# A change to a kernel

A Trainium2 kernel in Tile for eight cores. Each change is traced through the code before it is run; then its result is given, and at the end why.

## The inputs

From the reference program:

~~~python
D_MODEL = 1024
BATCH = 1
SEQ = 512
DEPTH = 2
GRID_W = 64
CTX_LEN = 256
N_MIXERS = 2
N_HEADS = 16
N_KV_HEADS = 4
HEAD_DIM = 64
GROUP = N_HEADS // N_KV_HEADS
Q_WIDTH = N_HEADS * HEAD_DIM
KV_WIDTH = N_KV_HEADS * HEAD_DIM
WINDOW = 128
BLOCK = 128
SPAN = BLOCK + 2 * WINDOW
ROPE_BASE = 10000.0
AXIS_DIM = HEAD_DIM // 2
FOURIER_GROUPS = 4
FOURIER_GROUP_CH = D_MODEL // FOURIER_GROUPS
D_FF = 2816
N_MOD = 9
LN_EPS = 1e-5
ALPHA = (2.0 * DEPTH) ** 0.25
BETA = (8.0 * DEPTH) ** -0.25
NEG_INF = -1e30
N_ATTN_LAYERS = (DEPTH + N_MIXERS - 1) // N_MIXERS
N_FOURIER_LAYERS = (DEPTH + N_MIXERS - 2) // N_MIXERS
kernel_name = "hybrid_window_sink_gqa_fnet_macaron_deepnorm"
_drawn_inputs = setup_float32
def setup_float32(seed: int = 0) -> dict:
    key = jax.random.key(0)
    ks = jax.random.split(key, 16)
    def nrm(k, shape, s):
        return jax.random.normal(k, shape, jnp.float32) * s
    qkv_w = Q_WIDTH + 2 * KV_WIDTH
    return {
        "x": nrm(ks[0], (BATCH, SEQ, D_MODEL), 1.0),
        "c": nrm(ks[1], (BATCH, D_MODEL), 1.0),
        "ctx": nrm(ks[2], (BATCH, CTX_LEN, D_MODEL), 1.0),
        "c_ctx": nrm(ks[3], (D_MODEL,), 1.0),
        "mod_w": nrm(ks[4], (DEPTH, D_MODEL, N_MOD * D_MODEL), D_MODEL ** -0.5),
        "mod_b": nrm(ks[5], (DEPTH, N_MOD * D_MODEL), 0.02),
        "ln_g": 1.0 + nrm(ks[6], (DEPTH, 3, D_MODEL), 0.02),
        "ln_b": nrm(ks[7], (DEPTH, 3, D_MODEL), 0.02),
        "ffn_wi": nrm(ks[8], (DEPTH, 2, D_MODEL, 2 * D_FF), D_MODEL ** -0.5),
        "ffn_wo": nrm(ks[9], (DEPTH, 2, D_FF, D_MODEL), BETA * D_FF ** -0.5),
        "attn_wqkv": nrm(ks[10], (N_ATTN_LAYERS, D_MODEL, qkv_w), D_MODEL ** -0.5),
        "attn_bqkv": nrm(ks[11], (N_ATTN_LAYERS, qkv_w), 0.02),
        "attn_wo": nrm(ks[12], (N_ATTN_LAYERS, Q_WIDTH, D_MODEL), BETA * Q_WIDTH ** -0.5),
        "attn_sink": nrm(ks[13], (N_ATTN_LAYERS, N_HEADS), 1.0),
        "fourier_wo": nrm(ks[14], (N_FOURIER_LAYERS, D_MODEL, D_MODEL), BETA * D_MODEL ** -0.5),
    }
def setup_float32(seed=0):
    import zlib
    import numpy as np
    out = dict(_drawn_inputs(seed))
    spreads = {}
    factors = {'mod_b': 4.112, 'attn_bqkv': 8.0, 'attn_sink': 8.0}
    for name, (base, spread) in spreads.items():
        noise = np.random.default_rng([zlib.crc32(name.encode()), seed]).standard_normal(out[name].shape)
        drawn = base * np.exp(spread * noise) if base else spread * noise
        out[name] = __import__('jax').numpy.asarray(drawn.astype(out[name].dtype))
    for name, factor in factors.items():
        out[name] = (out[name] * factor).astype(out[name].dtype)
    return out
def setup_inputs():
    return {k: jnp.asarray(v).astype(jnp.bfloat16) for k, v in setup_float32(0).items()}
~~~

## The kernel

This version passes the check below. Parts that the changes do not touch are left out, as marked.

~~~python
import math
import ml_dtypes
import numpy as np
import concourse.bass as bass
import concourse.tile as tile
from concourse import mybir
BF = mybir.dt.bfloat16
F32 = mybir.dt.float32
I32 = mybir.dt.int32
ACT = mybir.ActivationFunctionType
ALU = mybir.AluOpType
AX = mybir.AxisListType
ENG = mybir.EngineType
GROUPS = [list(range(8))]
CORES = ("core_a", "core_b", "hbm")
# ... lines 16 to 18 left out
FJ = [(0, 128), (128, 128), (256, 96)]
def input_shard_spec():
    return {
        "c": (None, CORES),
# ... lines 23 to 30 stand in the diff
    ident = np.eye(128, dtype=np.float32)
    row, col = np.arange(128)[:, None], np.arange(128)[None, :]
    upper = np.where(col > row, NEG, 0.0)
    lower = np.where(col < row, NEG, 0.0)
# ... lines 35 to 61 left out
    csl = np.stack([np.cos(a512), -np.sin(a512)], 0) / math.sqrt(512.0)
    csl = csl.reshape(2, 4, 128, 512).transpose(2, 0, 1, 3).reshape(128, 4096).astype(bf)
    return small, rope, csg, csl
def kernel(tc, ins, outs):
# ... lines 66 to 73 left out
    pending = []
    def pump(inst, n=1):
        for _ in range(n):
            if not pending:
                return
            for d in pending.pop(0)():
                tc.add_manual_dep(
                    d.ins, inst.ins.name,
                    mybir.DependencyInfo(mybir.DependencyClass.Sync, mybir.DependencyReason.DATA),
                    reason="spread the loads",
                )
    with (
        tc.sbuf_pool(name="const", bufs=1) as cp,
        tc.sbuf_pool(name="wts", bufs=2) as wp,
        tc.sbuf_pool(name="work", bufs=2) as wk,
        tc.psum_pool(name="psum", bufs=1) as pp,
    ):
        def mm_bank(shape, dt=F32):
# ... lines 92 to 109 stand in the diff
        ):
            sems = list(col.sems)
            def exchange(dst, src, **kw):
                sem = sems.pop(0)
                inc = col.remote_dma_broadcast_einops(dst, src, remote_sem=sem, **kw)
# ... lines 115 to 123 stand in the diff
            m_lo = small[:, 256:384]
            sel = [small[:, 384:512], small[:, 512:640]]
            x_raw = cp.tile([128, 6, 1024], BF, name="x_raw", tag="x_raw")
            vec_raw = cp.tile([96, 3, 128], BF, name="vec_raw")
            nc.sync.dma_start(out=small[:, 0:128], in_=small_d[:, 0:128])
            nc.sync.dma_start(out=x_raw[:, 4, :], in_=ins["ctx"][0, 0:128])
            nc.sync.dma_start(out=x_raw[:, 5, :], in_=ins["ctx"][0, 128:256])
            nc.sync.dma_start(out=vec_raw[0:72, 0, :], in_=ins["mod_b"][0, :].rearrange("(k p) -> k p", p=128))
            pid = nc.sync.partition_id()
            wi_t, wo_t = {}, {}
            def load_ffn(k, l, i):
                si = ins["ffn_wi"][l, i].rearrange("(c p) f -> p c f", p=128)
                so = ins["ffn_wo"][l, i]
# ... lines 137 to 141 left out
                def wo(j0, j1):
                    if k not in wo_t:
                        wo_t[k] = wp.tile([128, 3, 1024], BF, name="wo")
# ... lines 145 to 150 left out
                return parts, [lambda j=j: wo(j, j + 1) for j in range(3)]
            ls_i, ls_o = load_ffn(0, 0, 0)
            def load_mod(l, c0, c1):
                return [nc.sync.dma_start(out=modw[:, c0:c1], in_=ins["mod_w"][l, :, c0:c1])]
            wqkv = cp.tile([128, 8, 256], BF, name="wqkv")
            wsrc = ins["attn_wqkv"][0].rearrange("(c p) f -> p c f", p=128)
# ... lines 157 to 165 stand in the diff
                if not csl_box:
                    csl_box.append(cp.tile([128, 2, 4, 512], BF, name="csl", tag="x_raw"))
                return [nc.sync.dma_start(out=csl_box[0][:, i].rearrange("p b l -> p (b l)"),
                                          in_=csl_d[:, i * 2048:(i + 1) * 2048])]
            def load_attn_small():
                return [
                    nc.sync.dma_start(out=small[:, 128:640], in_=small_d[:, 128:640]),
                    nc.sync.dma_start(out=bqkv[:, 0:1], in_=ab[bass.ds(pid * 128, 128)].unsqueeze(1)),
                    nc.sync.dma_start(out=bqkv[0:64, 1:2], in_=ab[bass.ds((pid // 2) * 64 + 1024, 64)].unsqueeze(1)),
                    nc.sync.dma_start(out=bqkv[64:128, 1:2], in_=ab[bass.ds((pid // 2) * 64 + 1280, 64)].unsqueeze(1)),
                    nc.sync.dma_start(out=sink_b[:], in_=ins["attn_sink"][0:1, bass.ds(pid * 2, 2)].to_broadcast([128, 2])),
                    nc.sync.dma_start(out=rope[:], in_=rope_d[:, :]),
                ]
            def load_kv():
# ... lines 180 to 182 left out
                ]
            def load_q():
                return [nc.sync.dma_start(out=wqkv[:, :, 0:128], in_=wsrc[:, :, bass.ds(pid * 128, 128)])]
# ... lines 186 to 193 stand in the diff
            nc.scalar.activation(sc[:], cc[:], ACT.Silu)
            vecs = cp.tile([128, 3, 96], F32, name="vecs")
            def vec_T(i, rows):
                ps = misc_bank([128, 128], BF)
                nc.tensor.transpose(ps[:, 0:rows], vec_raw[0:rows, i, :], ident[0:rows, 0:rows])
                nc.vector.tensor_copy(vecs[:, i, 0:rows], ps[:, 0:rows])
            modv = [cp.tile([128, 72, 2], F32, name="modv0"), cp.tile([128, 72, 1], F32, name="modv1")]
            def mods_send(l, k0, k1, rx, nv):
                nk = k1 - k0
                ps = misc_bank([128, nk * nv])
                for k in range(nk):
                    nc.tensor.matmul(ps[:, k * nv:(k + 1) * nv], modw[:, (k0 + k) * 128:(k0 + k + 1) * 128],
                                     sc[:, 0:nv], start=True, stop=True)
                tx = cp.tile([128, nk * nv], F32, name=f"mod_tx{l}_{k0}")
                cpy = nc.vector.tensor_copy(tx[:], ps[:])
                exchange(rx[:], tx[:], repeat="R p f -> S p R f")
                return cpy
            def mods_recv(l, k0, k1, rx, nv):
                nk = k1 - k0
                dst = modv[l][:, k0:k1, :]
                red = wk.tile([128, nk * nv], F32, name="mod_red")
                nc.vector.tensor_reduce(red[:], rx[:].rearrange("p r f -> p f r"), axis=AX.X, op=ALU.add)
                nc.vector.tensor_tensor(dst, red[:].rearrange("p (k v) -> p k v", v=nv),
                                        vecs[:, l, k0:k1].unsqueeze(2).to_broadcast([128, nk, nv]), op=ALU.add)
            def modvec(l, j, v=0):
                return modv[l][:, j * 8:(j + 1) * 8, v]
            xT = cp.tile([128, 8, 6, 128], BF, name="xT")
            XA = cp.tile([128, 8, 6, 16], F32, name="XA")
            sc1 = cp.tile([128, 8, 2], F32, name="sc1")
            g_half = cp.tile([128, 8, 2], F32, name="g_half")
            def prep_x(b0):
                for b in (b0, b0 + 1):
                    ps = mm_bank([128, 8, 128], BF)
                    for c in range(8):
                        nc.tensor.transpose(ps[:, c, :], x_raw[:, b, c * 128:(c + 1) * 128], ident)
                    if b % 2:
                        nc.vector.tensor_copy(xT[:, :, b, :], ps[:])
                    else:
                        nc.scalar.copy(xT[:, :, b, :], ps[:])
                for b in (b0, b0 + 1):
                    nc.vector.tensor_scalar(XA[:, :, b, :], xT[:, :, b, bass.ds(pidv * 16, 16)], ALPHA, None, op0=ALU.mult)
            def mod_x(b0, v, eng):
                for c, e in enumerate(eng):
                    o = xT[:, c, b0:b0 + 2, :]
                    if e == "A":
                        nc.scalar.activation(o, o, ACT.Identity, bias=modv[0][:, c, v:v + 1], scale=sc1[:, c, v:v + 1])
# ... lines 240 to 249 stand in the diff
                for f in hooks.get(p, ()):
                    f()
            def reduce_out(n, gate, rs_dst, matmuls, loads, hooks):
                T = 8 * n
                for half in range(2):
                    src = wk.tile([128, 8, 4, n], BF, name="rs_src", tag=f"rs_src{n}", bufs=3)
# ... lines 256 to 262 stand in the diff
            def ffn(wid, rhs, n, gate, rs_dst, hooks={}, loads=4):
                T = 8 * n
                wa, wg = wi_t[wid]
                wo = wo_t[wid]
                hid = wk.tile([128, 3, T], BF, name="hid", tag=f"hid{n}")
                for j, (f0, m) in enumerate(FJ):
                    pg = mm_bank([128, T])
                    for c in range(8):
                        nc.tensor.matmul(pg[0:m, :], wg[:, c, f0:f0 + m], rhs(c), start=c == 0, stop=c == 7)
                    sg = wk.tile([128, T], BF, name="sg", tag=f"sg{n}")
                    nc.scalar.activation(sg[0:m, :], pg[0:m, :], ACT.Silu)
                    run(hooks, f"g{j}")
                    pa = mm_bank([128, T])
                    for c in range(8):
                        nc.tensor.matmul(pa[0:m, :], wa[:, c, f0:f0 + m], rhs(c), start=c == 0, stop=c == 7)
                    run(hooks, f"a{j}")
                    nc.vector.tensor_tensor(hid[0:m, j, :], pa[0:m, :], sg[0:m, :], op=ALU.mult)
                    run(hooks, f"h{j}")
                def matmuls(ps, c):
                    for j, (f0, m) in enumerate(FJ):
# ... lines 283 to 357 stand in the diff
                    hooks.setdefault(p, []).append(f)
                return hooks
            def lnrow(kind, l, i):
                o = (48 if kind == "b" else 0) + (l * 3 + i) * 8
                return vecs[:, 2, o:o + 8]
            def ln_params(l, i, ml, mj, v, nm):
                p = cp.tile([128, 4, 8], F32, name=f"lnp_{nm}")
                g, b = lnrow("g", l, i), lnrow("b", l, i)
                t = wk.tile([128, 8], F32, name="lnp_t")
                nc.vector.tensor_scalar(t[:], modvec(ml, 3 * mj + 1, v), 1.0, None, op0=ALU.add)
                nc.vector.tensor_tensor(p[:, 1], t[:], b, op=ALU.mult)
                nc.vector.scalar_tensor_tensor(p[:, 0], t[:], 0.375, g, op0=ALU.mult, op1=ALU.mult)
                nc.vector.tensor_tensor(p[:, 1], p[:, 1], modvec(ml, 3 * mj, v), op=ALU.add)
                nc.vector.tensor_scalar(p[:, 2], g, 0.375 * ALPHA, None, op0=ALU.mult)
                nc.vector.tensor_scalar(p[:, 3], b, ALPHA, None, op0=ALU.mult)
                return p[:, 0], p[:, 1], p[:, 2], p[:, 3]
            def half_gate(l, j, nm):
                t = cp.tile([128, 8], F32, name=f"gate_{nm}")
                nc.vector.tensor_scalar(t[:], modvec(l, 3 * j + 2), 0.5, None, op0=ALU.mult)
# ... lines 377 to 385 stand in the diff
            def load_x(b):
                return [nc.sync.dma_start(out=x_raw[:, b:b + 2, :],
                                          in_=ins["x"][0, b * 128:b * 128 + 256, :].rearrange("(b p) d -> p b d", p=128))]
            def load_ln():
                return [nc.sync.dma_start(out=vec_raw[0:48, 2, :], in_=ins["ln_g"].rearrange("l i (k p) -> (l i k) p", p=128)),
                        nc.sync.dma_start(out=vec_raw[48:96, 2, :], in_=ins["ln_b"].rearrange("l i (k p) -> (l i k) p", p=128))]
            pending += [ls_i[0], ls_i[1], lambda: load_mod(0, 2048, 3072), ls_i[2], ls_i[3], lambda: load_x(0)] + ls_o
            pump(cpy, len(pending))
            mods_recv(0, 0, 16, mod_rx[0], 2)
# ... lines 395 to 408 stand in the diff
                v = xT[:, :, b0:b0 + 2, :].rearrange("p c b (r t) -> p c r b t", r=8)
                return lambda c: v[:, c]
            def gate_recv():
                mods_recv(0, 16, 24, mod_rx[1], 2)
                nc.vector.tensor_scalar(g_half[:], modv[0][:, 16:24, :], 0.5, None, op0=ALU.mult)
            prm = {}
            def params0():
# ... lines 416 to 436 stand in the diff
            nc.vector.tensor_copy(bq[:, 1:2], bqkv[:, 1:2])
            qT = cp.tile([65, 4, 2, 128], BF, name="qT")
            kT = cp.tile([65, 6, 128], BF, name="kT")
            nc.gpsimd.memset(kT[64:65, :, :], 1.0)
            vt = cp.tile([128, 6, 65], BF, name="vt")
            nc.gpsimd.memset(vt[:, :, 64:65], 1.0)
# ... lines 443 to 452 stand in the diff
                    for c in range(8):
                        nc.tensor.matmul(ps[:], wqkv[:, c, which * 128:(which + 1) * 128], rhs(c), start=c == 0, stop=c == 7)
                    ev = wk.tile([128, nb, 8, 16], BF, name=f"qkv_ev{which}", tag=f"qkv_ev{which}")
                    nc.scalar.activation(ev[:], ps[:].rearrange("p (r b t) -> p b r t", r=8, b=nb), ACT.Identity,
                                         bias=bq[:, which:which + 1], scale=0.125 if which == 0 else 1.0)
                    evs[which] = ev
                for which in evs:
                    ev = evs[which]
                    evf = ev[:].rearrange("p b r t -> p (b r t)")
                    for h in ((0, 1) if which == 0 else (0,)):
                        pr = mm_bank([128, T])
                        nc.tensor.matmul(pr[:], sel[h], evf, start=True, stop=True)
                        dst = qT[0:64, b0:b0 + nb, h, :] if which == 0 else kT[0:64, b0:b0 + nb, :]
                        if b0 >= 4:
                            nc.vector.tensor_copy(dst, pr[0:64, :].rearrange("p (b t) -> p b t", b=nb))
                        else:
                            rt = wk.tile([128, T], BF, name="rt", tag="rt")
                            nc.vector.tensor_tensor(rt[:], pr[:], rope[:, b0 * 128:b0 * 128 + T], op=ALU.mult)
                            nc.vector.tensor_tensor(dst, rt[0:64, :].rearrange("p (b t) -> p b t", b=nb),
                                                    rt[64:128, :].rearrange("p (b t) -> p b t", b=nb), op=ALU.add)
# ... lines 473 to 479 left out
            def scores_max(b):
# ... lines 481 to 500 left out
            def exp_scores(b):
# ... lines 502 to 511 left out
                for i0 in range(0, len(keys), 2):
# ... lines 513 to 522 left out
                    nc.scalar.activation(PT[:, i0:i0 + g].rearrange("p g h q -> p g (h q)"), ps[:, 0:g, :], ACT.Exp)
                nc.scalar.activation(es[:], es[:], ACT.Exp)
                probs[b] = (PT, es)
            def weigh(b):
                PT, es = probs.pop(b)
                keys = keys_of(b)
                po = mm_bank([128, 2, 65])
# ... lines 530 to 532 left out
                den = wk.tile([128, 2], F32, name="den")
                nc.vector.tensor_tensor(den[:], es[:], po[:, :, 64], op=ALU.add)
                nc.vector.reciprocal(den[:], den[:])
                on = wk.tile([128, 2, 64], BF, name="on")
                for h in range(2):
                    nc.vector.tensor_scalar(on[:, h, :], po[:, h, 0:64], den[:, h:h + 1], None, op0=ALU.mult)
                probs[b] = on
            def turn(b):
# ... lines 541 to 561 stand in the diff
            scores_max(1)
            scores_max(2)
            exp_scores(1)
# ... lines 565 to 592 stand in the diff
                        nc.vector.tensor_tensor(h[:, 2 * i:2 * i + 2, d, :].rearrange("p g (c t) -> p g c t", c=2),
# ... lines 594 to 608 stand in the diff
                    ps = mm_bank([128, 256])
                    for c in range(2):
                        nc.tensor.matmul(ps[:], hc[:, c, b, :], csg[:, c, :], start=c == 0, stop=c == 1)
                    if b % 2:
# ... lines 613 to 648 stand in the diff
                    ps = mm_bank([n, 8, 128], BF)
                    for c in range(8):
                        nc.tensor.transpose(ps[:, c, :], h[:, c, :], ident)
# ... lines 652 to 666 stand in the diff
~~~

## The check

Each version is built for the chip and then run in the instruction-level simulator with its race detector on. The run must end, and the outputs must be finite and agree with the reference within bounds. A version can fail by a data race, a semaphore race, a deadlock, NaN or inf, wrong values, a read of memory that it has not written, or a refusal by the build. The simulator fills memory that was never written with NaN and refuses most reads of bytes that still belong to an earlier tile. Tile gives a tile its slot at its first write; tiles of one tag take their slots in the order in which the code first writes them, while other ready work may be reordered; a deadlock over slots is found when the kernel is built.

## Change 1, to the kernel above

~~~diff
--- before.py
+++ after.py
@@ -23,8 +23,6 @@
         "c_ctx": (CORES,),
         "mod_w": (None, CORES, None),
         "ffn_wo": (None, None, CORES, None),
-        "attn_wo": (None, CORES, None),
-        "fourier_wo": (None, CORES, None),
     }
 def _tables():
     bf = ml_dtypes.bfloat16
@@ -92,18 +90,22 @@
             return pp.tile(shape, dt, name="mm", tag="mm", bufs=7)
         def misc_bank(shape, dt=F32):
             return pp.tile(shape, dt, name="misc", tag="misc", bufs=1)
-        chunks = [(0, 2), (2, 2)]
         modw = cp.tile([128, 9216], BF, name="modw")
-        fin = [modw[0:32, 0:8192].rearrange("p (r f) -> p r f", r=8), cp.tile([32, 8, 1024], BF, name="fin_1")[:]]
+        fwo = modw[:, 0:8192].rearrange("p (r f) -> p r f", r=8)
+        awo = cp.tile([128, 8, 1024], BF, name="awo")
+        fin = {0: awo[0:32], 2: awo[32:48], 3: awo[64:80]}
         mod_rx = [cp.tile([128, 8, w], F32, name=f"mod_rx{i}") for i, w in enumerate((32, 16, 96, 72))]
-        rs_buf = {b0: [cp.tile([128, 8, nb * 64], BF, name=f"rs_{b0}_{i}")[:] for i in range(2)] for b0, nb in chunks + [(4, 2)]}
-        ag_buf = {b0: [cp.tile([128, 8, nb * 64], BF, name=f"ag_{b0}_{i}")[:] for i in range(2)] for b0, nb in chunks + [(4, 2)]}
-        fr_buf = {b0: cp.tile([128, 8, nb * 32], BF, name=f"fr_{b0}")[:] for b0, nb in chunks}
-        shared = fin + [t[:] for t in mod_rx]
+        whole, split = [(0, 2), (2, 2)], [(0, 2), (2, 1), (3, 1)]
+        every = [(0, 2), (2, 2), (2, 1), (3, 1), (4, 2)]
+        rs_buf = {k: [cp.tile([128, 8, k[1] * 64], BF, name=f"rs_{k[0]}_{k[1]}_{i}")[:] for i in range(2)] for k in every}
+        ag_buf = {k: [cp.tile([128, 8, k[1] * 64], BF, name=f"ag_{k[0]}_{i}")[:] for i in range(2)] for k in whole + [(4, 2)]}
+        ox_buf = {k: cp.tile([128, 8, k[1] * 16], BF, name=f"ox_{k[0]}")[:] for k in whole}
+        fr_buf = {k: cp.tile([128, 8, k[1] * 32], BF, name=f"fr_{k[0]}")[:] for k in split}
+        shared = list(fin.values()) + [t[:] for t in mod_rx]
         for d in (rs_buf, ag_buf):
             shared += [t for v in d.values() for t in v]
-        shared += list(fr_buf.values())
-        n_ex = 4 + 4 + len(chunks) * 22
+        shared += list(ox_buf.values()) + list(fr_buf.values())
+        n_ex = 54
         with (
             tc.manual_schedule(),
             tc.collective(replica_groups=GROUPS, shared_outs=shared, sems=n_ex) as col,
@@ -115,9 +117,9 @@
                 col.wait_inc(sem, inc, acquire=[dst])
             cc = cp.tile([128, 2], BF, name="cc")
             nc.sync.dma_start(out=modw[:, 0:2048], in_=ins["mod_w"][0, :, 0:2048])
+            nc.scalar.dma_start(out=cc[:, 0:1], in_=ins["c"][0, :].unsqueeze(1))
+            nc.scalar.dma_start(out=cc[:, 1:2], in_=ins["c_ctx"][:].unsqueeze(1))
             nc.scalar.preload_act_table(ACT.Silu)
-            nc.sync.dma_start(out=cc[:, 0:1], in_=ins["c"][0, :].unsqueeze(1))
-            nc.sync.dma_start(out=cc[:, 1:2], in_=ins["c_ctx"][:].unsqueeze(1))
             small = cp.tile([128, 640], BF, name="small")
             ident = small[:, 0:128]
             m_up = small[:, 128:256]
@@ -157,9 +159,7 @@
             bqkv = cp.tile([128, 2], BF, name="bqkv")
             sink_b = cp.tile([128, 2], BF, name="sink_b")
             rope = cp.tile([128, 512], BF, name="rope")
-            awo = cp.tile([128, 1024], BF, name="awo")
             csg = cp.tile([128, 2, 256], BF, name="csg")
-            fwo = cp.tile([128, 1024], BF, name="fwo")
             ab = ins["attn_bqkv"][0]
             csl_box = []
             def load_csl(i):
@@ -186,8 +186,9 @@
             def load_fourier():
                 return [
                     nc.sync.dma_start(out=csg[:].rearrange("p c m -> p (c m)"), in_=csg_d[bass.ds(pid * 128, 128), :]),
-                    nc.sync.dma_start(out=fwo[:], in_=ins["fourier_wo"][0]),
                 ]
+            def load_full(dst, src, r):
+                return [nc.sync.dma_start(out=dst[:, r:r + 4, :], in_=src[r * 128:r * 128 + 512, :].rearrange("(r p) f -> p r f", p=128))]
             ones = cp.tile([128, 128], BF, name="ones")
             nc.vector.memset(ones[:], 1.0 / 1024.0)
             sc = cp.tile([128, 2], BF, name="sc")
@@ -240,10 +241,10 @@
                     else:
                         g = nc.vector if e == "V" else nc.gpsimd
                         g.tensor_scalar(o, o, sc1[:, c, v:v + 1], modv[0][:, c, v:v + 1], op0=ALU.mult, op1=ALU.add)
-            def evac(c, src, ps, gate):
+            def evac(c, src, ps, gate, dve):
                 d = src[:, :, c % 4, :]
                 i = ps.rearrange("p (s t) -> p s t", s=8)
-                if c % 2:
+                if c in dve:
                     return nc.vector.tensor_scalar(d, i, gate[:, c:c + 1], None, op0=ALU.mult)
                 return nc.scalar.activation(d, i, ACT.Identity, scale=gate[:, c:c + 1])
             def run(hooks, p):
@@ -256,7 +257,7 @@
                     for c in range(half * 4, half * 4 + 4):
                         ps = mm_bank([128, T])
                         matmuls(ps, c)
-                        last = evac(c, src, ps[:], gate)
+                        last = evac(c, src, ps[:], gate, (3, 7) if n == 32 else (1, 3, 5, 7))
                         run(hooks, f"d{c}")
                     exchange(rs_dst[half], src[:].rearrange("p s c t -> p s (c t)"), rearrange="R p S f -> S p R f")
                 pump(last, loads)
@@ -283,75 +284,90 @@
                         nc.tensor.matmul(ps[:], wo[0:m, j, c * 128:(c + 1) * 128], hid[0:m, j, :],
                                          start=j == 0, stop=j == 2)
                 reduce_out(n, gate, rs_dst, matmuls, loads, hooks)
-            def proj(wo, rhs_ap, n, gate, rs_dst, loads=2, hooks={}):
-                def matmuls(ps, c):
-                    nc.tensor.matmul(ps[:], wo[:, c * 128:(c + 1) * 128], rhs_ap, start=True, stop=True)
-                reduce_out(n, gate, rs_dst, matmuls, loads, hooks)
-            def layer_norm(rx, n, xa, prm, h_out, keep=True):
+            def sum_up(rx, n, xa):
                 W = 4 * n
-                zz = wk.tile([128, 8, 2, n], BF, name="zz", tag=f"zz{n}")
-                z = zz[:, :, 0, :]
-                box = {}
-                def gather(i):
+                def gather(i, z):
                     r = rx[i]
-                    cs = slice(i * 4, i * 4 + 4)
                     s1 = wk.tile([128, 4, W], BF, name="s1", tag=f"s1{n}")
                     nc.vector.tensor_tensor(s1[:], r[:, 0:4, :], r[:, 4:8, :], op=ALU.add)
                     s2 = wk.tile([128, 2, W], BF, name="s2", tag=f"s2{n}")
                     nc.vector.tensor_tensor(s2[:], s1[:, 0:2, :], s1[:, 2:4, :], op=ALU.add)
                     s3 = wk.tile([128, W], BF, name="s3", tag=f"s3{n}")
                     nc.vector.tensor_tensor(s3[:], s2[:, 0, :], s2[:, 1, :], op=ALU.add)
-                    nc.vector.tensor_tensor(z[:, cs], s3[:].rearrange("p (c t) -> p c t", c=4), xa[:, cs], op=ALU.add)
-                    nc.scalar.activation(zz[:, cs, 1, :], z[:, cs], ACT.Square)
+                    nc.vector.tensor_tensor(z, s3[:].rearrange("p (c t) -> p c t", c=4), xa[:, i * 4:i * 4 + 4], op=ALU.add)
+                return gather
+            def project(wo, rx, n, xa, gate):
+                def gather(i, z):
+                    ps = mm_bank([128, 4, n])
+                    for c in range(4):
+                        o = (i * 4 + c) * 128
+                        for r in range(8):
+                            nc.tensor.matmul(ps[:, c, :], wo[:, r, o:o + 128], rx[:, r, :], start=r == 0, stop=r == 7)
+                    t = wk.tile([128, 4, n], F32, name="gy", tag=f"gy{n}")
+                    cs = slice(i * 4, i * 4 + 4)
+                    nc.vector.tensor_tensor(t[:], ps[:], gate[:, cs].unsqueeze(2).to_broadcast([128, 4, n]), op=ALU.mult)
+                    nc.vector.tensor_tensor(z, t[:], xa[:, cs], op=ALU.add)
+                return gather
+            def layer_norm(fetch, n, xa, prm, h_out, keep=True):
+                zz = wk.tile([128, 8, 2, n], BF, name="zz", tag=f"zz{n}")
+                z = zz[:, :, 0, :]
+                zc = wk.tile([128, 8, n], F32, name="zc", tag=f"zc{n}")
+                zg = wk.tile([128, 8, n], F32, name="zg", tag=f"zg{n}")
+                box = {}
+                H = [slice(0, 4), slice(4, 8)]
+                def row(v, k=4):
+                    return v[:].unsqueeze(1).to_broadcast([128, k, n])
+                def col(v, cs=slice(0, 8)):
+                    return v[:, cs].unsqueeze(2).to_broadcast([128, cs.stop - cs.start, n])
+                def gather(i):
+                    fetch(i, z[:, H[i]])
+                    nc.scalar.activation(zz[:, H[i], 1, :], z[:, H[i]], ACT.Square)
                 def stats():
                     ps = misc_bank([128, 2, n])
                     box["ps"] = ps
                     for c in range(8):
                         nc.tensor.matmul(ps[:], ones[:], zz[:, c], start=c == 0, stop=c == 7)
                 def rdev():
+                    G = prm[0]
                     mu, e2 = box["ps"][:, 0, :], box["ps"][:, 1, :]
-                    v, t, y, m, mr = (wk.tile([128, n], F32, name=f"ln_{k}", tag=f"ln_{k}{n}") for k in "vtymr")
+                    v, t, y, m = (wk.tile([128, n], F32, name=f"ln_{k}", tag=f"ln_{k}{n}") for k in "vtym")
+                    box["y"] = y
                     nc.vector.tensor_copy(m[:], mu)
                     nc.vector.tensor_tensor(t[:], m[:], m[:], op=ALU.mult)
+                    nc.vector.tensor_tensor(zc[:, H[0]], z[:, H[0]], row(m), op=ALU.subtract)
                     nc.vector.scalar_tensor_tensor(v[:], e2, EPS, t[:], op0=ALU.add, op1=ALU.subtract)
+                    nc.vector.tensor_tensor(zc[:, H[1]], z[:, H[1]], row(m), op=ALU.subtract)
                     nc.vector.tensor_scalar(v[:], v[:], EPS, None, op0=ALU.max)
+                    nc.vector.tensor_tensor(zg[:, H[0]], zc[:, H[0]], col(G, H[0]), op=ALU.mult)
                     nc.vector.tensor_scalar(y[:].bitcast(I32), v[:].bitcast(I32), -0.5, 1597463007.0, op0=ALU.mult, op1=ALU.add)
+                    nc.vector.tensor_tensor(zg[:, H[1]], zc[:, H[1]], col(G, H[1]), op=ALU.mult)
                     nc.vector.tensor_tensor(t[:], y[:], y[:], op=ALU.mult)
                     nc.vector.tensor_tensor(t[:], t[:], v[:], op=ALU.mult)
                     nc.vector.scalar_tensor_tensor(t[:], t[:], -10.0 / 3.0, t[:], op0=ALU.add, op1=ALU.mult)
                     nc.vector.scalar_tensor_tensor(y[:], t[:], 5.0, y[:], op0=ALU.add, op1=ALU.mult)
-                    nc.vector.tensor_tensor(mr[:], m[:], y[:], op=ALU.mult)
-                    box["y"], box["mr"] = y, mr
+                    if keep:
+                        nc.gpsimd.tensor_tensor(zc[:], zc[:], col(prm[2]), op=ALU.mult)
                 def apply():
-                    y, mr = box["y"], box["mr"]
-                    G, B, GA, BA = prm
-                    zn = wk.tile([128, 8, n], F32, name="zn", tag=f"zn{n}")
-                    hb = wk.tile([128, 8, n], F32, name="hb", tag=f"hb{n}")
-                    H = [slice(0, 4), slice(4, 8)]
-                    def row(v):
-                        return v[:].unsqueeze(1).to_broadcast([128, 4, n])
-                    def col(v, cs):
-                        return v[:, cs].unsqueeze(2).to_broadcast([128, 4, n])
+                    y = box["y"]
+                    B = prm[1]
                     for cs in H:
-                        nc.vector.tensor_tensor(zn[:, cs], z[:, cs], row(y), op=ALU.mult)
-                    for cs in H:
-                        nc.vector.tensor_tensor(zn[:, cs], zn[:, cs], row(mr), op=ALU.subtract)
-                    for cs in H:
-                        nc.vector.tensor_tensor(hb[:, cs], zn[:, cs], col(G, cs), op=ALU.mult)
+                        nc.vector.tensor_tensor(zg[:, cs], zg[:, cs], row(y), op=ALU.mult)
                     for i, cs in enumerate(H):
-                        h_out(i, hb[:, cs], col(B, cs))
+                        h_out(i, zg[:, cs], col(B, cs))
                     if keep:
-                        for cs in H:
-                            nc.gpsimd.tensor_tensor(zn[:, cs], zn[:, cs], col(GA, cs), op=ALU.mult)
-                            nc.gpsimd.tensor_tensor(xa[:, cs], zn[:, cs], col(BA, cs), op=ALU.add)
+                        nc.gpsimd.tensor_tensor(zc[:], zc[:], row(y, 8), op=ALU.mult)
+                        nc.gpsimd.tensor_tensor(xa, zc[:], col(prm[3]), op=ALU.add)
                 return lambda: gather(0), lambda: gather(1), stats, rdev, apply
-            def ln_ag(b0, nb, prm):
+            def ln_ag(b0, nb, prm, fetch=None):
                 n = nb * 16
+                xa = xa_of(b0, nb)
                 def h_out(i, hb, B):
                     h = wk.tile([128, 4, n], BF, name="h", tag=f"h{n}", bufs=4)
                     nc.vector.tensor_tensor(h[:], hb, B, op=ALU.add)
-                    exchange(ag_buf[b0][i], h[:].rearrange("p c t -> p (c t)"), repeat="R p f -> S p R f")
-                return layer_norm(rs_buf[b0], n, xa_of(b0, nb), prm, h_out)
+                    exchange(ag_buf[b0, nb][i], h[:].rearrange("p c t -> p (c t)"), repeat="R p f -> S p R f")
+                return layer_norm(fetch or sum_up(rs_buf[b0, nb], n, xa), n, xa, prm, h_out)
+            def ln_own(b0, nb, prm, wo, gate):
+                return ln_ag(b0, nb, prm, project(wo, ox_buf[b0, nb], nb * 16, xa_of(b0, nb), gate))
             def hooked(steps, at=("a0", "a0", "a1", "h1", "h2", "d0"), extra={}):
                 hooks = {k: list(v) for k, v in extra.items()}
                 for p, f in zip(at, steps):
@@ -377,9 +393,11 @@
                 return t[:]
             def xa_of(b0, nb):
                 return XA[:, :, b0:b0 + nb, :].rearrange("p c b t -> p c (b t)")
-            def ag_rhs(b0):
-                t = [v.rearrange("p r (c t) -> p c r t", c=4) for v in ag_buf[b0]]
-                return lambda c: t[c // 4][:, c % 4]
+            def ag_rhs(b0, nb, sub=None):
+                t = [v.rearrange("p r (c b t) -> p c r b t", c=4, b=nb) for v in ag_buf[b0, nb]]
+                if sub is None:
+                    return lambda c: t[c // 4][:, c % 4]
+                return lambda c: t[c // 4][:, c % 4, :, sub, :]
             cpy = mods_send(0, 0, 16, mod_rx[0], 2)
             prep_x(4)
             vec_T(0, 72)
@@ -395,14 +413,15 @@
             nc.vector.tensor_scalar(sc1[:], modv[0][:, 8:16, :], 1.0, None, op0=ALU.add)
             mod_x(4, 1, "VAVGVAVV")
             pending += [lambda: load_mod(0, 3072, 6144), lambda: load_mod(0, 6144, 9216), load_ln, lambda: load_x(2)]
-            pending += [load_kv, load_attn_small, load_q, lambda: [nc.sync.dma_start(out=awo[:], in_=ins["attn_wo"][0])],
+            pending += [load_kv, load_attn_small, load_q, lambda: load_full(awo, ins["attn_wo"][0], 0), lambda: load_full(awo, ins["attn_wo"][0], 4),
                         lambda: [nc.sync.dma_start(out=vec_raw[0:72, 1, :], in_=ins["mod_b"][1, :].rearrange("(k p) -> k p", p=128))]]
             pending += [lambda i=i: load_mod(1, i * 2304, (i + 1) * 2304) for i in range(4)]
             for k, l, i in ((1, 0, 1), (2, 1, 0)):
                 for ls in load_ffn(k, l, i):
                     pending += ls
                 if k == 2:
-                    pending += [load_fourier, lambda: load_csl(0), lambda: load_csl(1)]
+                    pending += [load_fourier, lambda: load_csl(0), lambda: load_csl(1),
+                                lambda: load_full(fwo, ins["fourier_wo"][0], 0), lambda: load_full(fwo, ins["fourier_wo"][0], 4)]
             for ls in load_ffn(3, 1, 1):
                 pending += ls
             def rhs0(b0):
@@ -416,21 +435,23 @@
                 mods_recv(0, 24, 72, mod_rx[2], 2)
                 prm["c"] = ln_params(0, 0, 0, 1, 1, "c")
                 prm["f1"] = ln_params(0, 0, 0, 1, 0, "f1")
-            ffn(0, rhs0(4), 32, g_half[:, :, 1], rs_buf[4], {
-                "a0": [lambda: mods_send(0, 16, 24, mod_rx[1], 2)],
-                "a1": [gate_recv], "h1": [lambda: prep_x(0)], "h2": [lambda: mod_x(0, 0, "VAVGVAVG")]}, loads=4)
-            ffn(0, rhs0(0), 32, g_half[:, :, 0], rs_buf[0], {
-                "a1": [lambda: mods_send(0, 24, 72, mod_rx[2], 2), lambda: vec_T(2, 96)],
+            def gate_send():
+                pump(mods_send(0, 16, 24, mod_rx[1], 2), 4)
+            ffn(0, rhs0(4), 32, g_half[:, :, 1], rs_buf[4, 2], {
+                "a0": [gate_send],
+                "a1": [gate_recv], "h1": [lambda: prep_x(0)], "h2": [lambda: mod_x(0, 0, "VAVGVAVG")]}, loads=2)
+            C = []
+            def ln_c(i):
+                if i == 0:
+                    C.extend(ln_ag(4, 2, prm["c"]))
+                C[i]()
+            ffn(0, rhs0(0), 32, g_half[:, :, 0], rs_buf[0, 2], {
                 "h0": [lambda: prep_x(2)], "h1": [lambda: mod_x(2, 0, "AGAGAGAV")],
-                "d3": [params0]}, loads=5)
-            late = {}
-            def mk(nm, b0, p):
-                late[nm] = ln_ag(b0, 2, prm[p])
-            mk("c", 4, "c")
-            mk("a", 0, "f1")
-            C, A = late["c"], late["a"]
-            ffn(0, rhs0(2), 32, g_half[:, :, 0], rs_buf[2], {
-                "g0": [C[0], C[1]], "a0": [C[2]], "h0": [C[3], C[4]],
+                "a2": [lambda: mods_send(0, 24, 72, mod_rx[2], 2), lambda: vec_T(2, 96)],
+                "d3": [params0, lambda: ln_c(0)], "d4": [lambda: ln_c(1)], "d5": [lambda: ln_c(2)]}, loads=5)
+            A = ln_ag(0, 2, prm["f1"])
+            ffn(0, rhs0(2), 32, g_half[:, :, 0], rs_buf[2, 2], {
+                "g0": [lambda: ln_c(3), lambda: ln_c(4)],
                 "h1": [A[0], A[1]], "a2": [A[2]], "h2": [A[3], A[4]]}, loads=4)
             bq = cp.tile([128, 2], F32, name="bq")
             nc.vector.tensor_scalar(bq[:, 0:1], bqkv[:, 0:1], 0.125, None, op0=ALU.mult)
@@ -443,10 +464,10 @@
             negms = [cp.tile([128, 2, 65], BF, name=f"negm{b}") for b in range(4)]
             for t in negms:
                 nc.gpsimd.memset(t[:], 0.0)
-            oT = cp.tile([128, 4, 128], BF, name="oT")
+            oT = {k: cp.tile([128, 8, k[1], 16], BF, name=f"oT_{k[0]}") for k in whole}
             def qkv(b0, nb):
                 n, T = nb * 16, nb * 128
-                rhs = ag_rhs(b0)
+                rhs = ag_rhs(b0, nb)
                 evs = {}
                 for which in ((1, 0) if b0 < 4 else (1,)):
                     ps = mm_bank([128, T])
@@ -541,21 +562,23 @@
                 on = probs.pop(b)
                 pt = misc_bank([128, 128], BF)
                 nc.tensor.transpose(pt[:], on[:].rearrange("p h d -> p (h d)"), ident)
-                pump(nc.vector.tensor_copy(oT[:, b, :], pt[:]))
-            def oT_rhs(b0, nb):
-                return oT[:, b0:b0 + nb, :].rearrange("p b (r t) -> p r b t", r=8)
+                k = whole[b // 2]
+                pump(nc.vector.tensor_copy(oT[k][:, :, b % 2, :], pt[:].rearrange("p (r t) -> p r t", r=8)), 3)
+                if b % 2:
+                    exchange(ox_buf[k], oT[k][:].rearrange("p r b t -> p r (b t)"), rearrange="R p S f -> S p R f")
             lnb = ln_ag(2, 2, prm["f1"])
+            nc.scalar.preload_act_table(ACT.Exp)
             qkv(4, 2)
             lnb[0]()
+            qkv(0, 2)
             lnb[1]()
-            qkv(0, 2)
+            scores_max(0)
+            vec_T(1, 72)
             lnb[2]()
             lnb[3]()
             lnb[4]()
-            scores_max(0)
-            vec_T(1, 72)
+            exp_scores(0)
             mods_send(1, 0, 72, mod_rx[3], 1)
-            exp_scores(0)
             weigh(0)
             turn(0)
             qkv(2, 2)
@@ -565,28 +588,32 @@
             weigh(1)
             exp_scores(2)
             turn(1)
+            prm["at"] = ln_params(0, 1, 0, 2, 0, "at")
             gate_a = modvec(0, 5)
-            proj(awo, oT_rhs(0, 2), 32, gate_a, rs_buf[0])
+            lna = ln_own(0, 2, prm["at"], awo, gate_a)
             scores_max(3)
             weigh(2)
+            lna[0]()
+            lna[1]()
             exp_scores(3)
+            nc.scalar.preload_act_table(ACT.Silu)
             turn(2)
-            mods_recv(1, 0, 72, mod_rx[3], 1)
-            prm["at"] = ln_params(0, 1, 0, 2, 0, "at")
+            lna[2]()
+            lna[3]()
+            lna[4]()
             weigh(3)
             turn(3)
-            lna = ln_ag(0, 2, prm["at"])
-            proj(awo, oT_rhs(2, 2), 32, gate_a, rs_buf[2])
-            for f in lna:
-                f()
+            lnb = ln_own(2, 2, prm["at"], awo, gate_a)
+            mods_recv(1, 0, 72, mod_rx[3], 1)
             gate = half_gate(0, 2, "f2")
             prm["f2"] = ln_params(0, 2, 1, 0, 0, "f2")
             gate1 = half_gate(1, 0, "g1")
             prm["g1"] = ln_params(1, 0, 1, 1, 0, "g1")
-            ffn(1, ag_rhs(0), 32, gate, rs_buf[0], hooked(ln_ag(2, 2, prm["at"])))
-            ffn(1, ag_rhs(2), 32, gate, rs_buf[2], hooked(ln_ag(0, 2, prm["f2"])))
+            ffn(1, ag_rhs(0, 2), 32, gate, rs_buf[0, 2], hooked(lnb))
+            ffn(1, ag_rhs(2, 2), 32, gate, rs_buf[2, 2], hooked(ln_ag(0, 2, prm["f2"])))
             def ln_fr(b0, nb):
                 n = nb * 16
+                xa = xa_of(b0, nb)
                 h = wk.tile([128, 4, 2, 2 * n], BF, name="hf", tag=f"hf{n}")
                 def h_out(i, hb, B):
                     for d in range(2):
@@ -594,15 +621,17 @@
                                                 hb.rearrange("p (g c) t -> p g c t", g=2),
                                                 B.rearrange("p (g c) t -> p g c t", g=2), op=ALU.add)
                     if i == 1:
-                        exchange(fr_buf[b0], h[:].rearrange("p g d f -> p (g d) f"), rearrange="R p S f -> S p R f")
-                return layer_norm(rs_buf[b0], n, xa_of(b0, nb), prm["g1"], h_out)
-            ffn(2, ag_rhs(0), 32, gate1, rs_buf[0], hooked(ln_ag(2, 2, prm["f2"])))
-            ffn(2, ag_rhs(2), 32, gate1, rs_buf[2], hooked(ln_fr(0, 2)), loads=5)
+                        exchange(fr_buf[b0, nb], h[:].rearrange("p g d f -> p (g d) f"), rearrange="R p S f -> S p R f")
+                return layer_norm(sum_up(rs_buf[b0, nb], n, xa), n, xa, prm["g1"], h_out)
+            small_at = ("g0", "a0", "a1", "h1", "h2")
+            ffn(2, ag_rhs(0, 2), 32, gate1, rs_buf[0, 2], hooked(ln_ag(2, 2, prm["f2"])), loads=4)
+            ffn(2, ag_rhs(2, 2, 0), 16, gate1, rs_buf[2, 1], hooked(ln_fr(0, 2)), loads=3)
+            ffn(2, ag_rhs(2, 2, 1), 16, gate1, rs_buf[3, 1], hooked(ln_fr(2, 1)), loads=3)
             csl = csl_box[0]
             AB = cp.tile([128, 4, 256], BF, name="AB")
             def dft_ch(b0, nb):
-                fr = fr_buf[b0].rearrange("p r (c b t) -> p c b r t", c=2, b=nb)
-                hc = wk.tile([128, 2, nb, 128], BF, name="hc")
+                fr = fr_buf[b0, nb].rearrange("p r (c b t) -> p c b r t", c=2, b=nb)
+                hc = wk.tile([128, 2, nb, 128], BF, name="hc", tag=f"hc{nb}", bufs=1 + (nb == 1))
                 nc.vector.tensor_copy(hc[:, 0].rearrange("p b (r t) -> p b r t", r=8), fr[:, 0])
                 nc.scalar.copy(hc[:, 1].rearrange("p b (r t) -> p b r t", r=8), fr[:, 1])
                 for b in range(nb):
@@ -613,36 +642,49 @@
                         nc.vector.tensor_copy(AB[:, b0 + b, :], ps[:])
                     else:
                         nc.scalar.copy(AB[:, b0 + b, :], ps[:])
-            lnf = ln_fr(2, 2)
+            f_ps = {}
+            def dft_seq(b0, blocks):
+                if b0 not in f_ps:
+                    f_ps[b0] = mm_bank([128, 256])
+                for b in blocks:
+                    for t in range(2):
+                        nc.tensor.matmul(f_ps[b0][:], AB[:, b, t * 128:(t + 1) * 128], csl[:, t, b, b0 * 128:b0 * 128 + 256],
+                                         start=b == 0 and t == 0, stop=b == 3 and t == 1)
+            fT = {k: cp.tile([128, 8, k[1], 16], BF, name=f"fT_{k[0]}") for k in whole}
+            def f_send(k):
+                for b in range(k[1]):
+                    src = f_ps[k[0]][:, b * 128:(b + 1) * 128].rearrange("p (r t) -> p r t", r=8)
+                    nc.vector.tensor_copy(fT[k][:, :, b, :], src)
+                exchange(ox_buf[k], fT[k][:].rearrange("p r b t -> p r (b t)"), rearrange="R p S f -> S p R f")
+            lnf = ln_fr(3, 1)
+            dft_ch(0, 2)
             lnf[0]()
             lnf[1]()
-            dft_ch(0, 2)
+            dft_ch(2, 1)
             lnf[2]()
+            dft_seq(0, (0, 1, 2))
+            dft_seq(2, (0, 1, 2))
             lnf[3]()
             lnf[4]()
             prm["fo"] = ln_params(1, 1, 1, 2, 0, "fo")
-            dft_ch(2, 2)
             gate = modvec(1, 5)
             gate2 = half_gate(1, 2, "g2")
-            fT = cp.tile([128, 4, 128], BF, name="fT")
-            for half in range(2):
-                ps = mm_bank([128, 256])
-                for i in range(8):
-                    b, t = i // 2, i % 2
-                    nc.tensor.matmul(ps[:], AB[:, b, t * 128:(t + 1) * 128], csl[:, t, b, half * 256:(half + 1) * 256],
-                                     start=i == 0, stop=i == 7)
-                nc.vector.tensor_copy(fT[:, half * 2:half * 2 + 2, :], ps[:].rearrange("p (b t) -> p b t", b=2))
-            for half in range(2):
-                proj(fwo, fT[:, half * 2:half * 2 + 2, :].rearrange("p b (r t) -> p r b t", r=8), 32, gate,
-                     rs_buf[half * 2], loads=4)
-            for f in ln_ag(0, 2, prm["fo"]):
-                f()
             gl = cp.tile([128, 8], F32, name="gl")
             nc.vector.tensor_scalar(gl[:], lnrow("g", 1, 2), 0.375, None, op0=ALU.mult)
             gl, bl = gl[:], lnrow("b", 1, 2)
+            dft_ch(3, 1)
+            dft_seq(0, (3,))
+            f_send((0, 2))
+            dft_seq(2, (3,))
+            f_send((2, 2))
+            lna = ln_own(0, 2, prm["fo"], fwo, gate)
+            lnb = ln_own(2, 2, prm["fo"], fwo, gate)
+            for f in lna:
+                f()
             def ln_out(b0, nb):
                 n = nb * 16
-                h = wk.tile([128, 8, n], BF, name="ho", tag=f"ho{n}")
+                xa = xa_of(b0, nb)
+                h = wk.tile([128, 8, n], BF, name="ho", tag=f"ho{n}", bufs=1 + (n == 16))
                 def h_out(i, hb, B):
                     nc.vector.tensor_tensor(h[:, i * 4:i * 4 + 4], hb, B, op=ALU.add)
                 def send():
@@ -652,15 +694,17 @@
                     o = wk.tile([n, 1024], BF, name="o_row", tag=f"o_row{n}", bufs=1)
                     nc.vector.tensor_copy(o[:, 0:512], ps[:, 0:4, :].rearrange("p c d -> p (c d)"))
                     nc.scalar.copy(o[:, 512:1024], ps[:, 4:8, :].rearrange("p c d -> p (c d)"))
-                    fin_t = fin[b0 // 2]
-                    exchange(fin_t[0:n], o[:], repeat="R p f -> S p R f")
+                    exchange(fin[b0], o[:], repeat="R p f -> S p R f")
                     for b in range(nb):
                         nc.sync.dma_start(
                             out=out[0, (b0 + b) * 128:(b0 + b + 1) * 128, :].rearrange("(r t) d -> t r d", r=8),
-                            in_=fin_t[b * 16:(b + 1) * 16])
-                return (*layer_norm(rs_buf[b0], n, xa_of(b0, nb), (gl, bl, None, None), h_out, keep=False), send)
-            ffn(3, ag_rhs(0), 32, gate2, rs_buf[0], hooked(ln_ag(2, 2, prm["fo"])))
-            ffn(3, ag_rhs(2), 32, gate2, rs_buf[2], hooked(ln_out(0, 2), ("a0", "a0", "a1", "h1", "h2", "d7")))
-            for f in ln_out(2, 2):
+                            in_=fin[b0][b * 16:(b + 1) * 16])
+                return (*layer_norm(sum_up(rs_buf[b0, nb], n, xa), n, xa, (gl, bl, None, None), h_out, keep=False), send)
+            at = ("a0", "a0", "a1", "h1", "h2", "d7")
+            ffn(3, ag_rhs(0, 2), 32, gate2, rs_buf[0, 2], hooked(lnb))
+            ffn(3, ag_rhs(2, 2, 0), 16, gate2, rs_buf[2, 1], hooked(ln_out(0, 2), at))
+            ffn(3, ag_rhs(2, 2, 1), 16, gate2, rs_buf[3, 1], hooked(ln_out(2, 1), at))
+            for f in ln_out(3, 1):
                 f()
             assert not pending, len(pending)
+            assert not sems, len(sems)
~~~

### Trace

1. The diff in order.
   - Shard spec: `attn_wo` and `fourier_wo` become whole inputs.
   - Buffers: `fwo` is a view of `modw`, `awo` is [128,8,1024], and `fin` is three partition slices of `awo`. `rs_buf`/`ag_buf`/`fr_buf` are keyed by (b0, nb), `ox_buf` is new, and `n_ex = 54`.
   - `cc` loads move to the ACT queue. `load_full` is added.
   - `evac` takes a DVE list. `proj` is replaced by `project`.
   - `layer_norm` is reordered around `zc`/`zg`. `ln_own` is new.
   - `ag_rhs` gains `sub`.
   - The pending list, the pump counts and the hooks of ffn 0 change.
   - Attention: `oT` per chunk, an exchange in `turn`, a new order.
   - Second half: blocks 2 and 3 run singly; `dft_seq` and `f_send` are added; there are three `ln_out` calls.

2. Does the semaphore count match? `mods_send` 4. `reduce_out` makes 2 per ffn call: 3+2+3+3 = 11 calls, 22. `ln_ag`/`ln_own`: c, f1, f1, at, at, f2, f2, fo, fo = 9, 18. `ln_fr` 3, `turn` at b=1,3 2, `f_send` 2, `ln_out` 3. The sum is 54, so `assert not sems` holds.

3. Are the loads traced in the right places? `pump(last, loads)` stands outside the half loop, once per ffn. Taking four `parts` per `load_ffn` (as `ls_i[0..3]` shows), the queue is: 1-2 rest of mod 0, 3 ln, 4 x(2), 5 kv, 6 attn small, 7 q, 8-9 awo, 10 mod_b, 11-14 mod 1, 15-21 ffn k=1, 22-28 k=2, 29 csg, 30-31 csl, 32-33 fwo, 34-40 k=3.
   - `gate_send` pumps 1-4 and the first ffn ends at 6. The second ends at 11, the third at 15, and four turns at 3 each reach 27.
   - ffn 1 gives 31 and 35, ffn 2 gives 39 and then the rest. The final assert holds; unseen pumps could only advance this.

4. Can a load overwrite something still needed? Item 11 overwrites `modw`, and it is traced at the end of the second ffn, after `mods_send(0, 24, 72...)` at `a2`. Items 32-33 write `fwo` after `mods_send(1, 0, 72...)` in attention. Items 34 on take the k=1 weight slots after the last ffn 1 matmuls. Item 10 precedes `vec_T(1, 72)`, 15-21 precede ffn 1, and 28 arrives with the first ffn 1 call. Every one is in place.

5. Does `ln_c(0)` find its parameters? At `d3` the list is `[params0, lambda: ln_c(0)]`, so `prm["c"]` exists. `mods_recv(0,24,72)` waits for sends every core traced at `a2`, earlier than `d3`, so no cycle forms. `ln_c(2)` at `d5` holds the single misc bank until `ln_c(3)` at `g0`; nothing between asks for `misc`.

6. Can a fast core overwrite a slow one's buffer?
   - `ag_buf[0,2]` is rewritten by `ln_own` only after ox from all cores, and each core's ox follows its `turn(1)`, hence its `qkv(0,2)` reads.
   - `ag_buf[2,2]` in ffn 2 is read by sub 0 and sub 1, and is rewritten for fo after `f_send((2,2))` of all cores. That needs fr(3,1), whose sender needed the rs parts of every core's sub 1. Ordered.
   - `rs_buf[2,1]` is rewritten in ffn 3 only after fo gathers, which follow every core's `ln_fr(2,1)`.
   - `ox_buf` second use follows `ag` sends made after the first reads.
   - `fin` overwrites `awo` long after `lnb` of "at" read it, through the same chain.

7. Is `project` the same sum? `load_full` puts row r*128+p at `dst[p, r]`; `oT[k]` goes out as `p r (b t)` with `R p S f -> S p R f`, so `rx[:, r, :]` carries core r's 128 rows for the owner's 32 tokens. The loop `wo[:, r, o:o + 128]` over r=0..7 contracts all 1024 rows: for i=0,c=0 o=0, for i=1,c=3 o=896. Gate and `xa` follow. Four groups share one bank, each opening with start after the previous has finished. The Trainium skill's PSUM page says start clears bits and not data, and that only groups open at once are hurt; these are sequential.

8. `dft_seq`: does an accumulation survive the gap? `f_ps[0]` and `f_ps[2]` are separate `mm` tiles; start is at b=0,t=0 and stop at b=3,t=1. In the gap only `dft_ch(3,1)` takes another `mm` tile, and `ln_fr(3,1)` uses misc and no matmul in these banks. Blocks 0, 1, 2 of `AB` are written before use. The csl columns `b0*128..+256` are 0..256 and 256..512, as before.

9. The norm arithmetic: `zg = (z-m)*G`, times y, plus B; `zc` times GA, times y, plus BA into `xa`. `zc` is scaled by GpSimd after both `zg` reads in program order, and Tile orders that WAR. GpSimd operands are all SBUF. With `keep=False` the None entries are not touched.

10. Shapes at n=16: T=128, rs source `p s (c t)` is 8x64, matching `rs_buf[2,1]`; `ag_rhs(..., sub)` gives [128,8,16]. `hf` f=32 matches fr [128,8,32]. `o` [16,1024] goes to `awo[32:48]` or `awo[64:80]`, read back as [16,8,1024]. Source and destination partitions differ, which is a DMA matter and not an engine operand.

11. Space, in bytes per partition. Constants: modw 18432, awo 16384, mod_rx 6912, rs 16384, ag 12288, ox and fr 3072, x_raw 12288, xT 12288, the rest about 25 K, near 123 K. Weights at 352 columns: 22528+12288. The work pool adds up to about 53 K, with the new 16-wide tags some 14 K of it. The total is near 211-212 K against 212992 from the skill's 208 KiB. Tile shapes in left-out lines (weights, scores, `PT`) are assumed here, so an exact total cannot be formed. The single buffers for `ho` and `hc2` and `fin` inside `awo` hold the growth down; no printed line shows an overflow.

12. Slots: `o_row16` has one buffer for two sends; the second waits for the first send's reads, which depend on nothing later. `zc`, `zg`, `gy` are first written in call order.

13. Forecast: nothing traced breaks. The riskiest new access is the remote write into `awo` slices, ordered by the fo exchanges that follow each core's last `awo` read. The remaining doubt is the tight SBUF total, which the unseen lines decide. A pass is expected.

Verdict before the run: it passes the check (chance of passing: 71 in 100).

### Result

The version passed the check.

## Why change 1 passed

A near version deadlocked:

~~~text
concourse.bass_interp.DeadlockException: Deadlock detected!
Tile misc_984 (needed by I-985, InstMatmult from kernel.py::199) is waiting for a slot of tag 'misc' (without tag= or offset=, a tile's tag is its name) of pool 'psum' (bufs=1); all of that tag's slots are held by misc_975.
If the tiles on a line above must be live at the same time, raise bufs= for their tag or give some of them another tag.
Core 0, ins I-986, InstTensorCopy from kernel.py::200 deadlocked waiting for instruction I-985, InstMatmult from kernel.py::199 to complete in instruction I-986
[cut]
~~~

From that version to this one:

~~~diff
--- before.py
+++ after.py
@@ -574,6 +574,6 @@
             lnb[1]()
             scores_max(0)
+            vec_T(1, 72)
             lnb[2]()
-            vec_T(1, 72)
             lnb[3]()
             lnb[4]()
~~~

The message decides the rule: tag `misc` has one slot (`bufs=1`), so a second `misc` tile cannot be written until the first's last reader has run.

In the norm, `stats()` writes its sums into `misc_bank([128, 2, n])` and `rdev()` reads them on DVE, so nothing traced between the two may ask for a `misc` tile that DVE has to read before it reaches `rdev()`. `vec_T` does: it transposes into `misc_bank([128, 128], BF)` and copies out on DVE.

The near version has `lnb[2]()`, `vec_T(1, 72)`, `lnb[3]()`. Its message fits: `misc_984`, needed by matmul I-985, waits while `misc_975` holds the slot, and the copy I-986 waits for I-985. Lines 199 and 200 of that file are the transpose and the copy in `vec_T`, so I-985 and I-986 are these two; the eight numbers between `misc_975` and `misc_984` match the eight matmuls of `stats`, so `misc_975` is its tile. The readers that would free the slot sit in `lnb[3]`, traced behind that copy on DVE, so the wait closes on itself.

Here `vec_T(1, 72)` stands before `lnb[2]()`, so its copy frees the slot first, and `lnb[3]()` follows `lnb[2]()` directly. Two other split pairs hold too: between `ln_c(2)` and `ln_c(3)` only `mm` banks are taken, and between `lnf[2]` and `lnf[3]` `dft_seq` uses `mm`. The kernel before the change ran all of `lnb` before `scores_max(0)` and `vec_T(1, 72)`.

On a chip. No chip run of this version is shown, and a pass in the simulator leaves that open.

The trace in hindsight. The forecast was right. No step breaks the argument, though step 11's single buffer for `ho` holds only for the 32-wide tag: `bufs=1 + (n == 16)` gives the 16-wide one two. The counts recompute: 54 exchanges, 40 queued loads, the listed byte figures. Step 5 came nearest to the deciding rule, holding the one `misc` bank from `ln_c(2)` to `ln_c(3)`, and step 8 kept `dft_seq` out of `misc`. Neither, nor step 12, tried the moved `vec_T(1, 72)` against `lnb[2]` and `lnb[3]`, the place where the near version deadlocked, so a real risk stayed unexamined. Step 13 named the `awo` writes as riskiest instead. Step 11 rested on left-out shapes; the pass settles that space suffices, not the estimated total.

To carry over. When calls are reordered around a split norm under a tag with `bufs=1`, list every taker of that tag between the call that writes the tile and the call that reads it last, not only inside the hooks.
